# A change to a kernel

A Trainium2 kernel in raw Bass. Each change is traced through the code before it is run; then its result is given, and at the end why.

## The inputs

From the reference program:

~~~python
D_MODEL = 1024
BATCH = 1
SEQ = 256
DEPTH = 2
CHUNK = 64
D_MIX = D_MODEL
D_LRU = D_MIX // 2
LRU_BLOCKS = 8
LRU_BLOCK = D_LRU // LRU_BLOCKS
CONV_WIDTH = 4
LRU_C = 8.0
D_ATTN = D_MIX - D_LRU
HEAD_DIM = 64
N_Q_HEADS = D_ATTN // HEAD_DIM
N_KV_HEADS = 2
Q_PER_KV = N_Q_HEADS // N_KV_HEADS
D_KV = N_KV_HEADS * HEAD_DIM
WINDOW = 128
WINDOW_CHUNKS = WINDOW // CHUNK
BAND = WINDOW_CHUNKS * CHUNK
ROT_DIM = HEAD_DIM // 4
ROPE_THETA = 500000.0
MASK_VALUE = -1e30
OFF_GATE = D_LRU
OFF_Q = 2 * D_LRU
OFF_K = OFF_Q + D_ATTN
OFF_V = OFF_K + D_KV
D_IN = OFF_V + D_KV
D_FF = 2816
N_EXPERTS = 8
TOP_K = 2
D_FF_EXPERT = 2816
MOE_BLOCK = 256
N_DENSE = (DEPTH + 1) // 2
N_MOE = DEPTH // 2
DEEPNORM_ALPHA = (2 * DEPTH) ** 0.25
DEEPNORM_BETA = (8 * DEPTH) ** -0.25
LN_EPS = 1e-5
kernel_name = 'hybrid_rglru_swa_moe_deepnorm'
F32 = jnp.float32
~~~

The reference program's inputs, by name, type and shape:

~~~text
x: float32 [1, 256, 1024]
ln1_g: float32 [2, 1024]
ln1_b: float32 [2, 1024]
w_in: float32 [2, 1024, 1792]
conv_w: float32 [2, 4, 512]
conv_b: float32 [2, 512]
lru_wa: float32 [2, 8, 64, 64]
lru_ba: float32 [2, 512]
lru_wx: float32 [2, 8, 64, 64]
lru_bx: float32 [2, 512]
lru_lambda: float32 [2, 512]
attn_sink: float32 [2, 8]
w_out: float32 [2, 1024, 1024]
ln2_g: float32 [2, 1024]
ln2_b: float32 [2, 1024]
ffn_w_gate: float32 [1, 1024, 2816]
ffn_w_up: float32 [1, 1024, 2816]
ffn_w_down: float32 [1, 2816, 1024]
router_w: float32 [1, 1024, 8]
router_b: float32 [1, 8]
exp_w_gate: float32 [1, 8, 1024, 2816]
exp_w_up: float32 [1, 8, 1024, 2816]
exp_w_down: float32 [1, 8, 2816, 1024]
~~~

## The kernel

This version passes the check below. Parts that the changes do not touch are left out, as marked.

~~~python
from contextlib import ExitStack
import numpy as np
import concourse.bass as bass
from concourse import mybir
F32 = mybir.dt.float32
F32R = mybir.dt.float32r
I32 = mybir.dt.int32
U32 = mybir.dt.uint32
ALU = mybir.AluOpType
ACT = mybir.ActivationFunctionType
AX = mybir.AxisListType.X
P = 128
T = 256
NT = T // P
D = 1024
KT = D // P
DEPTH = 2
DLRU = 512
CT = DLRU // P
# ... lines 20 to 26 left out
FC = 256
NCH = F // FC
NE = 8
# ... lines 30 to 32 left out
PW = 2048
RING = 11
SPLIT = 3
HW = PW // 2
MIXP = 11
FFP = 3 * NCH
STREAM = 2 * MIXP + FFP
NPIECE = STREAM + NE * FFP
# ... lines 41 to 48 left out
T_MID = STEP[("D", NCH - 2)]
SCAT_AFTER = {3: 0, 6: 1}
ACC_AT = {4: 0, 7: 1}
ST_AFTER = 8
ST_AT = 9
# ... lines 54 to 59 stand in the diff
    def __init__(self, eng, sem):
        self.eng, self.sem, self.base, self.k = eng, sem, 0, 0
    def link(self, ins):
        self.k += 1
        ins.then_inc(self.sem, 1)
        self.eng.wait_ge(self.sem, self.base + self.k)
def build(nc, W, x_d, par_d, wbd_d, gb_d, cst_d, rt_d, out_d):
    with ExitStack() as ctx:
        def sb(name, shape, dt=F32):
            return ctx.enter_context(nc.sbuf_tensor(name, shape, dt))
        def sem(name):
            return ctx.enter_context(nc.semaphore(name))
        raw = sb("raw", [P, RING, PW])
# ... lines 73 to 75 left out
        ah = sb("ah", [P, KT * T], F32R)
        al = sb("al", [P, KT * T], F32R)
        hth = sb("hth", [P, NT, FC], F32R)
        htl = sb("htl", [P, NT, FC], F32R)
        ident = sb("ident", [P, P])
# ... lines 81 to 87 left out
        njob_i = sb("njob_i", [P, 1], I32)
        junk = sb("junk", [P, 8])
        with nc.sbuf_tensor("scr", [P, 10384], F32) as scr:
            pass
        rtab = sb("rtab", [P, 3 * P + KT * NE + NE])
# ... lines 93 to 104 stand in the diff
        xgl = al[:, 0:KT * P].rearrange("p (k s) -> p k s", k=KT)
        def region(first, n, pat=None, **kw):
            r = scr[:, first:first + n]
            return r.rearrange(pat, **kw) if pat else r
        wbd = region(0, 1024, pat="p (g c n) -> p g c n", g=2, c=CT)
        avec = region(0, 1024, pat="p (c t) -> p c t", c=CT)
        up = region(1024, 1040, pat="p (c t) -> p c t", c=CT)
        tmp = region(1024, 1024, pat="p (c t) -> p c t", c=CT)
        uc = region(2064, 1024, pat="p (c t) -> p c t", c=CT)
        ri = region(3088, 2048, pat="p (g c t) -> p g c t", g=2, c=CT)
        pt = region(3088, 2048, pat="p (b r q) -> p b r q", b=4, r=4)
        gel = region(5136, 1024, pat="p (c t) -> p c t", c=CT)
# ... lines 117 to 126 left out
        hs = region(0, NT * FC, pat="p (t n) -> p t n", t=NT)
        tri = rtab[:, 0:P]
        ones = rtab[:, P:2 * P]
# ... lines 130 to 140 stand in the diff
        ixf = small(48, 16, "p (t e) -> p t e", t=NT)
        oh = small(64, 32, "p (a t e) -> p a t e", a=2, t=NT)
# ... lines 143 to 150 left out
        hbuf = ((hth[:, :, :], htl[:, :, :]),
                tuple(a[:, 0:NT * FC].rearrange("p (t n) -> p t n", t=NT) for a in (yh, yl)))
# ... lines 153 to 158 stand in the diff
        x_in = [sem(f"x_in{t}") for t in range(NT)]
        ident_in = sem("ident_in")
        cs_in = sem("cs_in")
        par_in = sem("par_in")
# ... lines 163 to 168 stand in the diff
        xTl_rdy = sem("xTl_rdy")
# ... lines 170 to 174 left out
        gelu_rdy = sem("gelu_rdy")
# ... lines 176 to 181 left out
        v_rdy = sem("v_rdy")
        sq_rdy = sem("sq_rdy")
        ylru_rdy = sem("ylru_rdy")
        yh_rdy = sem("yh_rdy")
        yl_rdy = sem("yl_rdy")
# ... lines 187 to 191 left out
        rw_h = sem("rw_h")
        rw_l = sem("rw_l")
        yh_sb = sem("yh_sb")
        xn_h = sem("xn_h")
        xn_l = sem("xn_l")
# ... lines 197 to 204 left out
        h_rdy = sem("h_rdy")
# ... lines 206 to 211 stand in the diff
        mk_rdy = sem("mk_rdy")
# ... lines 213 to 215 left out
        xg_ps = sem("xg_ps")
        xgh_rdy = sem("xgh_rdy")
        xgl_rdy = sem("xgl_rdy")
# ... lines 219 to 223 left out
        dve_step = sem("dve_step")
# ... lines 225 to 233 left out
        @block.sync
# ... lines 235 to 242 stand in the diff
            with sp.Fori(1, rounds) as r:
                for s in range(RING):
                    sp.wait_ge(lo_rdy, r * (2 * RING) + 2 * (s + 1 - RING))
                    sp.dma_start(raw[:, s, :], W[bass.ds(r * RING + s, 1)].rearrange("a p n -> (a p) n")
                                 ).then_inc(raw_in[s], 16)
            sp.wait_ge(tab_rdy, 1)
            njob = sp.value_load(njob_i[0:1, 0:1], min_val=NE, max_val=2 * NE)
            with sp.If(njob > NE):
                with sp.Fori(rounds, njob * (FFP // RING) + STREAM // RING) as r:
                    for s in range(RING):
                        sp.wait_ge(lo_rdy, r * (2 * RING) + 2 * (s + 1 - RING))
                        sp.dma_start(raw[:, s, :],
                                     W[bass.ds(r * RING + (s - NE * FFP), 1)].rearrange("a p n -> (a p) n")
                                     ).then_inc(raw_in[s], 16)
            for s in range(2):
                sp.wait_ge(lo_rdy, njob * (2 * FFP) + 2 * (STREAM + s + 1 - RING))
                sp.dma_start(raw[:, s, :], W[STREAM + s]).then_inc(raw_in[s], 16)
            for t in range(NT):
                for n in range(2):
                    sp.wait_ge(x_rdy, 2 * ((2 * DEPTH - 1) * NT + t) + n + 1)
                    sp.dma_start(out_d[t][:, n * 512:(n + 1) * 512],
                                 acc[:, t, n * 512:(n + 1) * 512]).then_inc(out_done, 16)
            sp.wait_ge(out_done, 16 * 2 * NT)
        @block.gpsimd
        def _(pool):
            pool.dma_start(par[:], par_d).then_inc(par_in, 16)
            pool.dma_start(cs[:], cst_d[:, P:P + 64].rearrange("p (t a n) -> p t a n", t=NT, a=2)).then_inc(cs_in, 16)
            for l in range(DEPTH):
                if l:
# ... lines 272 to 278 stand in the diff
                pool.wait_ge(x_rdy, 2 * NT * (2 * l + 1))
# ... lines 280 to 285 left out
        def _(pe):
            def piece(p, h=1):
                pe.wait_ge(lo_rdy, 2 * p + h + 1)
            def transpose_x(ph, t):
                for g in range(2):
# ... lines 291 to 293 left out
                    else:
                        pe.wait_ge(x_rdy, 2 * (NT * (ph - 1) + t) + g + 1)
                    for k in range(4):
# ... lines 297 to 302 stand in the diff
                nc.tensor.matmul(out, sh, mh, start=first, stop=False, skip_group_check=True)
                nc.tensor.matmul(out, sh, ml, start=False, stop=False, skip_group_check=True)
                return nc.tensor.matmul(out, sl, mh, start=False, stop=last, skip_group_check=True)
            def mixer(l):
                p0 = l * (MIXP + FFP)
# ... lines 308 to 311 left out
                def channels(p, b):
                    piece(p)
                    wh, wl = wslot(p)
                    for c in range(2):
                        for k in range(KT):
                            last = three(bank[:, b, c * T:(c + 1) * T], wh[:, k, c * P:(c + 1) * P],
                                         wl[:, k, c * P:(c + 1) * P], xTh[:, k, :], xTl[:, k, :], k == 0, k == KT - 1)
                            if c and k % 4 == 3:
                                last.then_inc(used, 1)
                def rows(p, b, t, first=False):
                    wh, wl = wslot(p)
                    for k in range(KT):
# ... lines 324 to 329 left out
                        if t == NT - 1 and k % 4 == 3:
                            last.then_inc(used, 1)
                def gates(cp):
                    pe.wait_ge(wbd_in, 16 * (l + 1))
                    pe.wait_ge(uc_rdy, CT * l + 2 * cp + 2)
                    for g in range(2):
                        b = cp if g == 0 else 7 - cp
                        for c in range(2):
# ... lines 338 to 343 stand in the diff
                rows(p0, 2, 0, True)
                if l:
                    transpose_x(2 * l, 1)
                rows(p0, 2, 1, True)
                channels(p0 + 1, 0)
# ... lines 349 to 373 left out
                for b in range(4):
                    t, s = b // 2, b % 2
                    d0 = s * HD
                    if SB[b] == 6:
                        pe.wait_ge(gelu_rdy, 2 * (l + 1))
                    for r in range(4):
# ... lines 380 to 389 left out
                        last = nc.tensor.matmul(dst[64:128, :], qT[d0:d0 + HD, r, (q + 1) * CH:(q + 2) * CH],
                                                kT[d0:d0 + HD, g, (q + 1) * CH:(q + 3) * CH],
# ... lines 392 to 399 stand in the diff
                    pe.wait_ge(p_rdy, 4 * l + b + 1)
                    for r in range(4):
                        last = nc.tensor.transpose(bank[:, SB[b], r * P:(r + 1) * P], pr[:, b, r, :], ident[:])
                    last.then_inc(pt_ps, 1)
                pe.wait_ge(pt_sb, 4 * (l + 1))
                for g in range(NKV):
# ... lines 406 to 412 left out
                                                        start=True, stop=True)
# ... lines 414 to 420 stand in the diff
                    piece(p, k)
                    last = downmm(p % SPLIT, k, act_t(t, k), first and k == 0, last_piece and k == 1, t)
                    if t == NT - 1:
                        last.then_inc(used, 1)
                if last_piece and t == 0:
                    last.then_inc(y0_ps, 1)
            def downmm(slot, k, parts, st, en, t):
# ... lines 428 to 430 left out
                for n in range(2):
                    nc.tensor.matmul(bank[:, 2 + 2 * t + n, :], sh, wh[:, n * 512:(n + 1) * 512], start=st, stop=False,
                                     skip_group_check=True)
# ... lines 434 to 451 left out
            def dense():
                def gate_up_tile(i, half, t):
                    for k in range(4):
                        if k % 2 == 0:
                            piece(MIXP + i, k // 2)
                        last = gate_up((MIXP + i) % SPLIT, half, k, xTh, xTl, t, t)
                        if t == NT - 1 and k % 2:
                            last.then_inc(used, 1)
                def turn_h(c):
                    pe.wait_ge(h_rdy, NT * (c + 1))
# ... lines 462 to 467 stand in the diff
                        split_ready(1, t, half)
                        gate_up_tile(half, half, t)
                for i, (kind, c) in enumerate(FFORDER):
# ... lines 471 to 482 left out
                            gate_up_tile(i, "AB".index(kind), t)
# ... lines 484 to 487 left out
            def gather(b):
# ... lines 489 to 493 left out
                last.then_inc(xg_ps, 1)
            def scatter(t, n, b):
                nc.tensor.matmul(bank[:, b, :], ST[:, t, :], yh[:, n * 512:(n + 1) * 512], start=True, stop=False)
# ... lines 497 to 512 stand in the diff
                nc.tensor.matmul(bank[:, 3, NE:2 * NE], tri, mk[:, 1, :], start=False, stop=True)
# ... lines 514 to 519 stand in the diff
            router()
            pe.wait_ge(S_rdy, 1)
            pe.wait_ge(xn_l, 2)
# ... lines 523 to 525 left out
            njob = pe.value_load(njob_i[0:1, 0:1], min_val=NE, max_val=2 * NE)
            hb, sb0 = NCH, NT * NCH
            with pe.Fori(0, njob) as j:
                def turn_h(c):
# ... lines 530 to 536 stand in the diff
                        pe.wait_ge(lo_rdy, j * (2 * FFP) + (2 * (STREAM + i) + h + 1))
                        if kind == "D":
                            if h == 0:
                                if c == 0:
                                    pe.wait_ge(yl_sb, j + 1)
                                pe.wait_ge(hTl_rdy, j * NCH + (hb + c + 1))
# ... lines 543 to 548 stand in the diff
                        if i == T_MID and h == 0:
                            turn_h(NCH - 1)
# ... lines 551 to 572 left out
                for t in range(NT):
                    scatter(t, n, LB[2 * n + t])
# ... lines 575 to 581 stand in the diff
                nc.scalar.activation(whi[:, p % SPLIT, h * HW:(h + 1) * HW], raw[:, p % RING, h * HW:(h + 1) * HW],
                                     ACT.Copy).then_inc(hi_rdy, 1)
# ... lines 584 to 586 left out
            def split_x(ph, t):
                for g in range(2):
                    act.wait_ge(xT_ps, 4 * ph + 2 * t + g + 1)
                    nc.scalar.activation(xTh[:, 4 * g:4 * g + 4, t * P:(t + 1) * P],
                                         bank[:, xbank(t, g), :].rearrange("p (k t) -> p k t", k=4),
                                         ACT.Copy).then_inc(xTh_rdy, 1)
            def std(ph, split):
                nc.scalar.activation(junk[:, ph:ph + 1], ident[:, 0:1], ACT.Sqrt)
                for t in range(NT):
                    act.wait_ge(var_rdy, NT * ph + t + 1)
# ... lines 597 to 602 stand in the diff
                    act.wait_ge(nsp_rdy, 1)
                    nc.scalar.activation(nsp[:, 2], nsp[:, 1], ACT.Exp, scale=-1.0).then_inc(nsp_e, 1)
# ... lines 605 to 610 left out
                def rows_out(j, b, o):
                    act.wait_ge(used, 2 * (p0 + j + 1))
                    nc.scalar.activation(qkv[:, :, o * 256:(o + 1) * 256],
                                         bank[:, b, :].rearrange("p (t n) -> p t n", t=NT),
                                         ACT.Copy).then_inc(qkv_sb, 1)
# ... lines 616 to 626 left out
                for j in range(2):
                    act.wait_ge(used, 2 * (p0 + j + 2))
                    nc.scalar.activation(up[:, 2 * j:2 * j + 2, TAPS:TAPS + T],
                                         bank[:, j, :].rearrange("p (c t) -> p c t", c=2), ACT.Copy).then_inc(u_sb, 1)
# ... lines 631 to 637 left out
                for c in range(CT):
                    nc.scalar.activation(avec[:, c, :], ri[:, 0, c, :], ACT.Exp, scale=nsp[:, 0, l, c:c + 1])
                for c in range(CT):
# ... lines 641 to 646 stand in the diff
                                         ACT.Copy).then_inc(qT_sb, 1)
# ... lines 648 to 663 stand in the diff
                    for r in range(4):
# ... lines 665 to 671 left out
                for b in range(4):
                    act.wait_ge(pt_ps, 4 * l + b + 1)
                    nc.scalar.activation(pt[:, b], bank[:, SB[b], :].rearrange("p (r q) -> p r q", r=4),
                                         ACT.Copy).then_inc(pt_sb, 1)
                for g in range(2):
                    act.wait_ge(o_ps, 2 * l + g + 1)
                    nc.scalar.activation(xTh[:, 4 + 2 * g:6 + 2 * g, :],
                                         bank[:, g, :].rearrange("p (r t) -> p r t", r=2), ACT.Copy).then_inc(yh_rdy, 1)
                for j in range(3):
# ... lines 681 to 687 stand in the diff
                    act.wait_ge(hT_ps, c + 1)
                    nc.scalar.activation(hbuf[c % 2][0], bank[:, 6:8, 0:FC], ACT.Copy).then_inc(hTh_rdy, 1)
                nc.scalar.activation(junk[:, 4:5], ident[:, 0:1], ACT.Silu)
                for i in range(FFP):
                    if i in H_AT:
                        c = H_AT[i]
                        act.wait_ge(used, 2 * (MIXP + STEP[("B", c)] + 1))
                        if c:
                            act.wait_ge(hT_ps, c)
                        for t in range(NT):
                            nc.scalar.activation(hs[:, t, :], bank[:, t, 0:FC], ACT.Silu).then_inc(silu_rdy, 1)
# ... lines 699 to 704 left out
                std(1, True)
# ... lines 706 to 720 stand in the diff
            hb = NCH
            with act.Fori(0, njob) as j:
                def high_h(c):
                    act.wait_ge(hT_ps, j * NCH + (hb + c + 1))
                    nc.scalar.activation(hth[:, c % 2, :], bank[:, 6, 0:FC], ACT.Copy).then_inc(hTh_rdy, 1)
                nc.scalar.activation(junk[:, 5:6], ident[:, 0:1], ACT.Silu)
                for i in range(FFP):
                    if i == 0:
                        act.wait_ge(used, j * (2 * FFP) + 2 * STREAM)
                        nc.scalar.activation(yh[:], bank[:, 2:4, :].rearrange("p b n -> p (b n)"),
                                             ACT.Copy).then_inc(yh_sb, 1)
                    if i in H_AT:
                        c = H_AT[i]
                        act.wait_ge(used, j * (2 * FFP) + 2 * (STREAM + STEP[("B", c)] + 1))
                        act.wait_ge(hT_ps, j * NCH + (hb + c))
                        nc.scalar.activation(he[:], bank[:, c % 2, 0:FC], ACT.Silu).then_inc(silu_rdy, 1)
# ... lines 737 to 757 left out
        def _(dve):
            chain = Steps(dve, dve_step)
            link = chain.link
            V = nc.vector
            def lo_half(p, h):
                dve.wait_ge(hi_rdy, 2 * p + h + 1)
                V.tensor_tensor(wlo[:, p % SPLIT, h * HW:(h + 1) * HW], raw[:, p % RING, h * HW:(h + 1) * HW],
                                whi[:, p % SPLIT, h * HW:(h + 1) * HW].bitcast(F32), ALU.subtract).then_inc(lo_rdy, 1)
# ... lines 766 to 768 left out
            def split_x(ph, t):
                for g in range(2):
                    dve.wait_ge(xTh_rdy, 4 * ph + 2 * t + g + 1)
                    V.tensor_tensor(xTl[:, 4 * g:4 * g + 4, t * P:(t + 1) * P],
# ... lines 773 to 778 stand in the diff
                    if t == 0:
                        dve.wait_ge(y0_ps, ph + 1)
                    else:
                        dve.wait_ge(used, 2 * last_piece)
                    marks = []
                    for n in range(2):
                        sl = x[:, t, n * 512:(n + 1) * 512]
                        V.scalar_tensor_tensor(sl, sl, ALPHA, bank[:, 2 + 2 * t + n, :], ALU.mult,
                                               ALU.add).then_inc(chain.sem, 1)
# ... lines 788 to 790 left out
                def stats(t, marks):
                    for n in range(2):
                        if marks:
                            dve.wait_ge(chain.sem, marks[n])
                        V.bn_stats(bnst[:, t, n, :], src[:, t, n * 512:(n + 1) * 512]).then_inc(chain.sem, 1)
# ... lines 796 to 799 left out
                def scale(t):
                    dve.wait_ge(gb_in, 16 * (ph + 1))
                    marks = []
                    for n in range(2):
                        sl = src[:, t, n * 512:(n + 1) * 512]
                        V.scalar_tensor_tensor(sl, sl, mv[:, t, 0:1], g2[:, 0, n * 512:(n + 1) * 512],
                                               ALU.subtract, ALU.mult).then_inc(chain.sem, 1)
                        chain.k += 1
                        marks.append(chain.base + chain.k)
                    dve.wait_ge(std_rdy, NT * ph + t + 1)
                    link(V.reciprocal(rstd[:, t:t + 1], rstd[:, t:t + 1]))
                    for n in range(2):
                        sl = src[:, t, n * 512:(n + 1) * 512]
                        dve.wait_ge(chain.sem, marks[n])
                        V.scalar_tensor_tensor(sl, sl, rstd[:, t:t + 1], g2[:, 1, n * 512:(n + 1) * 512],
                                               ALU.mult, ALU.add).then_inc(x_rdy, 1)
# ... lines 816 to 819 left out
                marks = residual(1)
# ... lines 821 to 832 stand in the diff
                link(V.reciprocal(s2, s2))
                link(V.tensor_tensor(s, y, s2, ALU.mult))
                link(V.tensor_tensor(s2, s, s, ALU.mult))
                link(V.tensor_scalar(q, s2, 1.0 / 17.0, 1.0 / 15.0, ALU.mult, ALU.add))
# ... lines 837 to 839 left out
                link(V.tensor_tensor(q, q, s, ALU.mult))
                link(V.tensor_scalar(s, nsp[:, 0], 0.0, 8.0, ALU.max, ALU.mult))
                link(V.scalar_tensor_tensor(q, q, 16.0, s, ALU.mult, ALU.add))
                V.tensor_scalar(nsp[:, 0], q, -1.0, None, ALU.mult).then_inc(nsp_rdy, 1)
# ... lines 844 to 849 stand in the diff
                chain.k += 3
                dve.wait_ge(dve_step, chain.base + chain.k)
                if l == 0:
# ... lines 853 to 855 left out
                    split_x(0, 1)
# ... lines 857 to 862 stand in the diff
                    for tap in range(TAPS):
                        for c in (2 * j, 2 * j + 1):
                            w = pl[:, tap * CT + c:tap * CT + c + 1]
                            src = up[:, c, 1 + tap:1 + tap + T]
                            if tap == 0:
                                V.tensor_scalar(uc[:, c, :], src, w, pl[:, TAPS * CT + c:TAPS * CT + c + 1],
                                                ALU.mult, ALU.add).then_inc(chain.sem, 1)
                                chain.k += 1
                            else:
                                dve.wait_ge(chain.sem, chain.base + chain.k - 1)
                                ins = V.scalar_tensor_tensor(uc[:, c, :], src, w, uc[:, c, :], ALU.mult, ALU.add)
                                if tap == TAPS - 1:
                                    ins.then_inc(uc_rdy, 1)
                                    if c % 2 == 0:
                                        dve.wait_ge(chain.sem, chain.base + chain.k)
                                else:
                                    ins.then_inc(chain.sem, 1)
# ... lines 880 to 901 left out
                link(V.tensor_tensor(ri[:, 1], ri[:, 1], uc[:], ALU.mult))
                dve.wait_ge(at_rdy, l + 1)
                link(V.tensor_tensor(ri[:, 0], avec[:], avec[:], ALU.mult))
# ... lines 905 to 925 stand in the diff
                        link(V.memset(sc[0:CH, :, CH:P], -8.0e30))
                    m = sm[:, 0, 4 * b:4 * b + 4]
                    link(V.tensor_reduce(m, sc, AX, ALU.max))
                    link(V.scalar_tensor_tensor(m, m, 0.125, sink[:, 4 * b:4 * b + 4], ALU.mult, ALU.max))
                    V.tensor_scalar(sm[:, 1, 4 * b:4 * b + 4], m, -1.0, None, ALU.mult).then_inc(s_max, 1)
                V.tensor_tensor(sm[:, 3, :], sink, sm[:, 0, :], ALU.subtract).then_inc(s_max, 1)
                lo(p0 + 9)
                dve.wait_ge(es_rdy, l + 1)
                for b in range(4):
                    dve.wait_ge(s_exp, 4 * l + b + 1)
                    d = sm[:, 2, 4 * b:4 * b + 4]
                    link(V.tensor_tensor(d, d, sm[:, 3, 4 * b:4 * b + 4], ALU.add))
                    link(V.reciprocal(d, d))
# ... lines 939 to 952 stand in the diff
                    dve.wait_ge(hTh_rdy, c + 1)
                    hh, hl = hbuf[c % 2]
                    V.tensor_tensor(hl, bank[:, 6:8, 0:FC], hh.bitcast(F32), ALU.subtract).then_inc(hTl_rdy, 1)
                for i in range(FFP):
                    if i in H_AT:
                        c = H_AT[i]
                        for t in range(NT):
                            dve.wait_ge(silu_rdy, NT * c + t + 1)
                            V.tensor_tensor(hs[:, t, :], hs[:, t, :], bank[:, t, FC:2 * FC], ALU.mult).then_inc(h_rdy, 1)
# ... lines 962 to 973 left out
            V.memset(ps_[:], 4 * BIG).then_inc(dve_step, 1)
# ... lines 975 to 982 stand in the diff
            V.tensor_tensor(tw[:, 0, :], mx8[:, :, 1], mx8[:, :, 0], ALU.subtract).then_inc(tw_in, 1)
# ... lines 984 to 987 left out
            V.tensor_tensor(mk[:], oh[:, 0], oh[:, 1], ALU.add).then_inc(mk_rdy, 1)
# ... lines 989 to 1008 left out
            def one_hot(j):
                link(V.tensor_copy(pc.unsqueeze(2), ps_[:, :, bass.ds(j, 1)]))
                for t in range(NT):
# ... lines 1012 to 1028 stand in the diff
                V.tensor_scalar(acc[:, t, :], x[:, t, :], ALPHA, None, ALU.mult).then_inc(acc0_rdy, 1)
            dve.wait_ge(acc0_rdy, NT)
            dve.wait_ge(tab_rdy, 1)
            njob = dve.value_load(njob_i[0:1, 0:1], min_val=NE, max_val=2 * NE)
# ... lines 1033 to 1035 left out
            with dve.Fori(0, njob) as j:
                chain.base, chain.k = j * LINKS + c0, 0
                def low_h(c):
                    dve.wait_ge(hTh_rdy, j * NCH + (hb + c + 1))
                    V.tensor_tensor(htl[:, c % 2, :], bank[:, 6, 0:FC], hth[:, c % 2, :].bitcast(F32),
                                    ALU.subtract).then_inc(hTl_rdy, 1)
# ... lines 1042 to 1086 left out
def pack_weights(v):
    W = np.empty((NPIECE, P, PW), np.float32)
# ... lines 1089 to 1093 left out
        for i, (kind, c) in enumerate(FFORDER):
# ... lines 1095 to 1118 left out
def kernel(**inputs):
# ... lines 1120 to 1122 left out
    W = pack_weights(v)
# ... lines 1124 to 1164 left out
~~~

## The check

Each version is built for the chip and then run in the instruction-level simulator with its race detector on. The run must end, and the outputs must be finite and agree with the reference within bounds. A version can fail by a data race, a semaphore race, a deadlock, NaN or inf, wrong values, a read of memory that it has not written, or a refusal by the build. The simulator fills memory that was never written with NaN and refuses most reads of bytes that still belong to an earlier tile. The race detector takes semaphore waits and drains, with what follows from them, as order. Queue order serves between TensorE's matmuls and transposes, except in the row-tile case below; on another engine it does not order a compute instruction's write after an earlier compute instruction's read, whatever the distance. It also counts as data races, when nothing orders them, two engines on one PSUM bank and 32-partition quadrant, reads included; two matmuls from different row tiles of one tiling mode into one bank and quadrant; and two Pool instructions in which different Q7 cores both read or both write the same 16 partitions, the cores being counted from each operand's start partition. A wait on an engine's compute instruction covers its earlier compute instructions. Most reads of SBUF or PSUM bytes last written under another tensor's name are refused, padding included.

## Change 1, to the kernel above

~~~diff
--- before.py
+++ after.py
@@ -54,6 +54,7 @@
 S_AT = 11
 GATHER_AFTER = {14: 0, 17: 1}
 XG_AT = FFP - 1
+WARM = {"start": 8, "norm": 18, "rank": 10, "slots": 10}
 CHANW = TAPS * CT + 4 * CT
 PARW = CHANW + 2 * NH
 class Steps:
@@ -93,12 +94,12 @@
         msc = sb("msc", [P, 224])
         S = sb("S", [P, NT, P], F32R)
         ST = sb("ST", [P, NT, P], F32R)
-        yh = sb("yh", [P, D], F32R)
-        yl = sb("yl", [P, D], F32R)
-        he = sb("he", [P, FC])
-        acc = sb("acc", [P, NT, D])
         xnh = sb("xnh", [P, NT, D], F32R)
         xnl = sb("xnl", [P, NT, D], F32R)
+        he = sb("he", [P, FC])
+        yh = sb("yh", [P, D], F32R)
+        acc = sb("acc", [P, NT, D])
+        yl = sb("yl", [P, D], F32R)
         xTh = ah[:, :].rearrange("p (k t) -> p k t", k=KT)
         xTl = al[:, :].rearrange("p (k t) -> p k t", k=KT)
         xgh = ah[:, 0:KT * P].rearrange("p (k s) -> p k s", k=KT)
@@ -130,11 +131,11 @@
         iota = rtab[:, 2 * P:3 * P]
         rw = rtab[:, 3 * P:3 * P + KT * NE]
         rb = rtab[:, 3 * P + KT * NE:]
-        rwh = hth[:, 0, 0:KT * NE]
-        rwl = htl[:, 0, 0:KT * NE]
+        rw2 = hth[:, 0, 0:KT * 2 * NE].rearrange("p (k a e) -> p k a e", k=KT, a=2)
         def small(first, n, pat=None, **kw):
             r = msc[:, first:first + n]
             return r.rearrange(pat, **kw) if pat else r
+        lgs = he
         lg = small(0, 16, "p (t e) -> p t e", t=NT)
         mx8 = small(16, 16, "p (t e) -> p t e", t=NT)
         ix8 = small(32, 16, "p (t e) -> p t e", t=NT)
@@ -153,6 +154,7 @@
         gbx = x[:, :, :]
         bank = ctx.enter_context(nc.psum_tensor("bank", [P, 8, 512], F32))
         raw_in = [sem(f"raw_in{s}") for s in range(RING)]
+        first_in = sem("first_in")
         hi_rdy = sem("hi_rdy")
         lo_rdy = sem("lo_rdy")
         used = sem("piece_used")
@@ -163,6 +165,7 @@
         wbd_in = sem("wbd_in")
         gb_in = sem("gb_in")
         rt_in = sem("rt_in")
+        warm_rdy = sem("warm_rdy")
         x_rdy = sem("x_rdy")
         xT_ps = sem("xT_ps")
         xTh_rdy = sem("xTh_rdy")
@@ -206,6 +209,8 @@
         hT_ps = sem("hT_ps")
         hTh_rdy = sem("hTh_rdy")
         hTl_rdy = sem("hTl_rdy")
+        lgT_ps = sem("lgT_ps")
+        lgT_sb = sem("lgT_sb")
         lg_ps = sem("lg_ps")
         tw_in = sem("tw_in")
         tw_e = sem("tw_e")
@@ -235,8 +240,9 @@
         def _(sp):
             sp.dma_start(x[:, 0, :], x_d[0]).then_inc(x_in[0], 16)
             sp.dma_start(ident[:], cst_d[:, 0:P]).then_inc(ident_in, 16)
-            sp.dma_start(raw[:, 0, :], W[0]).then_inc(raw_in[0], 16)
+            sp.dma_start(raw[:, 0, 0:HW], W[0][:, 0:HW]).then_inc(first_in, 16)
             sp.dma_start(x[:, 1, :], x_d[1]).then_inc(x_in[1], 16)
+            sp.dma_start(raw[:, 0, HW:PW], W[0][:, HW:PW]).then_inc(raw_in[0], 16)
             for s in range(1, RING):
                 sp.dma_start(raw[:, s, :], W[s]).then_inc(raw_in[s], 16)
             rounds = NPIECE // RING
@@ -272,7 +278,7 @@
                     pool.wait_ge(x_rdy, 4 * l * NT)
                 pool.dma_start(scr[:, 0:1024], wbd_d[l]).then_inc(wbd_in, 16)
                 if l == DEPTH - 1:
-                    pool.wait_ge(ylru_rdy, DEPTH)
+                    pool.wait_ge(ylru_rdy, 2 * DEPTH)
                     pool.dma_start(rtab[:], rt_d).then_inc(rt_in, 16)
                 pool.wait_ge(pt_ps, 4 * (l + 1))
                 pool.dma_start(gb.rearrange("p a n -> p (a n)"), gb_d[2 * l]).then_inc(gb_in, 16)
@@ -297,6 +303,10 @@
                         last = nc.tensor.transpose(bank[:, xbank(t, g), k * P:(k + 1) * P],
                                                    x[:, t, (4 * g + k) * P:(4 * g + k + 1) * P], ident[:])
                     last.then_inc(xT_ps, 1)
+            def keep_warm(n, b):
+                for _ in range(n):
+                    nc.tensor.matmul(bank[:, b, :], ah[:, 4 * T:4 * T + P], ah[:, 4 * T:4 * T + 512],
+                                     start=True, stop=True)
             def split_ready(ph, t, g):
                 pe.wait_ge(xTl_rdy, 4 * ph + 2 * t + g + 1)
             def three(out, sh, sl, mh, ml, first, last):
@@ -338,6 +348,11 @@
                             last = nc.tensor.matmul(bank[:, b, c * T:(c + 1) * T], wbd[:, g, 2 * cp + c, :],
                                                     uc[:, 2 * cp + c, :], start=True, stop=True)
                         last.then_inc(gate_ps, 1)
+                if l == 0:
+                    pe.wait_ge(warm_rdy, 1)
+                    keep_warm(WARM["start"], 6)
+                else:
+                    keep_warm(WARM["norm"], 6)
                 transpose_x(2 * l, 0)
                 if l == 0:
                     transpose_x(0, 1)
@@ -392,8 +407,8 @@
                                                 start=True, stop=True)
                     last.then_inc(s_ps, 1)
                 pe.wait_ge(gelu_rdy, 2 * l + 1)
-                pe.wait_ge(yl_rdy, 3 * l + 1)
                 for j in range(2):
+                    pe.wait_ge(yl_rdy, 4 * l + j + 1)
                     for t in range(NT):
                         down(p0 + 7 + j, heads(j), j == 0, False, t)
                 for b in range(4):
@@ -414,7 +429,7 @@
                     last.then_inc(o_ps, 1)
                 for t in range(NT):
                     for j in range(2, 4):
-                        pe.wait_ge(yl_rdy, 3 * l + j)
+                        pe.wait_ge(yl_rdy, 4 * l + j + 1)
                         down(p0 + 7 + j, heads(j), False, j == 3, t)
             def down(p, act_t, first, last_piece, t):
                 for k in range(2):
@@ -462,6 +477,7 @@
                     if c:
                         pe.wait_ge(hTl_rdy, c)
                     transpose_h(lambda t, k: hs[:, t, k * P:(k + 1) * P], NT)
+                keep_warm(WARM["norm"], 6)
                 for t in range(NT):
                     transpose_x(1, t)
                     for half in range(2):
@@ -497,16 +513,24 @@
                 nc.tensor.matmul(bank[:, b, :], ST[:, t, :], yl[:, n * 512:(n + 1) * 512], start=False,
                                  stop=True).then_inc(sc_ps, 1)
             def router():
+                keep_warm(WARM["norm"], 6)
                 for t in range(NT):
                     transpose_x(3, t)
                     split_ready(3, t, 1)
                     if t == 0:
                         pe.wait_ge(rw_l, 1)
                     for k in range(KT):
-                        e8 = slice(k * NE, (k + 1) * NE)
-                        last = three(bank[:, 2, t * NE:(t + 1) * NE], xTh[:, k, t * P:(t + 1) * P],
-                                     xTl[:, k, t * P:(t + 1) * P], rwh[:, e8], rwl[:, e8], k == 0, k == KT - 1)
-                    last.then_inc(lg_ps, 1)
+                        nc.tensor.matmul(bank[0:2 * NE, 2, t * P:(t + 1) * P], rw2[:, k].rearrange("p a e -> p (a e)"),
+                                         xTh[:, k, t * P:(t + 1) * P], start=k == 0, stop=False, skip_group_check=True)
+                        last = nc.tensor.matmul(bank[0:NE, 2, t * P:(t + 1) * P], rw2[:, k, 0, :],
+                                                xTl[:, k, t * P:(t + 1) * P], start=False, stop=k == KT - 1,
+                                                skip_group_check=True)
+                    last.then_inc(lgT_ps, 1)
+                for t in range(NT):
+                    pe.wait_ge(lgT_sb, t + 1)
+                    nc.tensor.transpose(bank[:, 3, 3 * NE + 2 * t * NE:3 * NE + 2 * (t + 1) * NE],
+                                        lgs[0:2 * NE, t * P:(t + 1) * P], ident[0:2 * NE, 0:2 * NE]).then_inc(lg_ps, 1)
+                keep_warm(WARM["rank"], 4)
                 pe.wait_ge(mk_rdy, 1)
                 nc.tensor.matmul(bank[:, 3, 0:NE], tri, mk[:, 0, :], start=True, stop=True)
                 nc.tensor.matmul(bank[:, 3, NE:2 * NE], ones, mk[:, 0, :], start=True, stop=False)
@@ -514,6 +538,7 @@
                 nc.tensor.matmul(bank[:, 3, 2 * NE:3 * NE], ones, mk[:, 0, :], start=True, stop=False)
                 nc.tensor.matmul(bank[:, 3, 2 * NE:3 * NE], ones, mk[:, 1, :], start=False,
                                  stop=True).then_inc(pos_ps, 1)
+                keep_warm(WARM["slots"], 4)
             mixer(0)
             dense()
             mixer(1)
@@ -530,7 +555,6 @@
                     pe.wait_ge(h_rdy, j * NCH + (sb0 + c + 1))
                     pe.wait_ge(hTl_rdy, j * NCH + (hb + c))
                     transpose_h(lambda t, k: he[:, k * P:(k + 1) * P], 1)
-                pe.wait_ge(xgl_rdy, j + 1)
                 for i, (kind, c) in enumerate(FFORDER):
                     slot = (STREAM + i) % SPLIT
                     for h in range(2):
@@ -543,6 +567,8 @@
                             last = downmm(slot, h, (hth[:, c % 2, h * P:(h + 1) * P], htl[:, c % 2, h * P:(h + 1) * P]),
                                           c == 0 and h == 0, c == NCH - 1 and h == 1, 0)
                         else:
+                            if c == 0 and h == 0:
+                                pe.wait_ge(xgl_rdy, 2 * j + ("AB".index(kind) + 1))
                             for k in (2 * h, 2 * h + 1):
                                 last = gate_up(slot, "AB".index(kind), k, xgh, xgl, 0, c % 2)
                         last.then_inc(used, 1)
@@ -575,7 +601,9 @@
         @block.scalar
         def _(act):
             def hi_half(p, h):
-                if h == 0:
+                if p == 0 and h == 0:
+                    act.wait_ge(first_in, 16)
+                elif p == 0 or h == 0:
                     act.wait_ge(raw_in[p % RING], 16 * (p // RING + 1))
                 if p >= SPLIT:
                     act.wait_ge(used, 2 * (p - SPLIT) + h + 1)
@@ -597,6 +625,12 @@
                     nc.scalar.activation(rstd[:, t:t + 1], mv[:, t, 1:2], ACT.Sqrt).then_inc(std_rdy, 1)
                     if split:
                         split_x(ph + 1, t)
+                    if ph == 2:
+                        act.wait_ge(x_rdy, 2 * (2 * NT + t + 1))
+                        nc.scalar.activation(xnh[:, t, :], x[:, t, :], ACT.Copy).then_inc(xn_h, 1)
+                        act.wait_ge(lgT_ps, t + 1)
+                        nc.scalar.activation(lgs[0:2 * NE, t * P:(t + 1) * P], bank[0:2 * NE, 2, t * P:(t + 1) * P],
+                                             ACT.Copy).then_inc(lgT_sb, 1)
             def mixer(l):
                 p0 = l * (MIXP + FFP)
                 if l == 0:
@@ -641,6 +675,14 @@
                     last = nc.scalar.activation(tmp[:, c, :], ri[:, 0, c, :], ACT.Tanh, scale=nsp[:, 1, l, c:c + 1])
                 last.then_inc(at_rdy, 1)
                 hi(p0 + 8)
+                def gelu(j):
+                    act.wait_ge(used, 2 * (p0 + 6 + j))
+                    nc.scalar.activation(gel[:, 2 * j:2 * j + 2, :],
+                                         bank[:, 5 + j, :].rearrange("p (c t) -> p c t", c=2),
+                                         ACT.Gelu_apprx_tanh).then_inc(gelu_rdy, 1)
+                act.wait_ge(v_rdy, l + 1)
+                nc.scalar.activation(ri[:, 0], tmp[:], ACT.Sqrt).then_inc(sq_rdy, 1)
+                gelu(0)
                 for b in range(2):
                     act.wait_ge(qT_ps, 3 * l + b + 1)
                     nc.scalar.activation(qT[:, 2 * b:2 * b + 2, :], bank[:, 3 + b, :].rearrange("p (r t) -> p r t", r=2),
@@ -648,16 +690,13 @@
                 act.wait_ge(qT_ps, 3 * l + 3)
                 nc.scalar.activation(kT[:, :, CH:CH + T], bank[:, 2, :].rearrange("p (g t) -> p g t", g=NKV),
                                      ACT.Copy).then_inc(qT_sb, 1)
-                act.wait_ge(v_rdy, l + 1)
-                nc.scalar.activation(ri[:, 0], tmp[:], ACT.Sqrt).then_inc(sq_rdy, 1)
-                for j in range(2):
-                    act.wait_ge(used, 2 * (p0 + 6 + j))
-                    nc.scalar.activation(gel[:, 2 * j:2 * j + 2, :],
-                                         bank[:, 5 + j, :].rearrange("p (c t) -> p c t", c=2),
-                                         ACT.Gelu_apprx_tanh).then_inc(gelu_rdy, 1)
-                act.wait_ge(ylru_rdy, l + 1)
                 act.wait_ge(used, 2 * (p0 + 7))
-                nc.scalar.activation(ah[:, 0:CT * T], tmp[:].rearrange("p c t -> p (c t)"), ACT.Copy).then_inc(yh_rdy, 1)
+                for g in range(2):
+                    act.wait_ge(ylru_rdy, 2 * l + g + 1)
+                    nc.scalar.activation(xTh[:, 2 * g:2 * g + 2, :], tmp[:, 2 * g:2 * g + 2, :],
+                                         ACT.Copy).then_inc(yh_rdy, 1)
+                    if g == 0:
+                        gelu(1)
                 hi(p0 + 9)
                 for b in range(4):
                     act.wait_ge(s_max, 5 * l + b + 1)
@@ -681,7 +720,8 @@
                     hi(p0 + 10 + j)
                 if l == DEPTH - 1:
                     act.wait_ge(rt_in, 16)
-                    nc.scalar.activation(rwh, rw, ACT.Copy).then_inc(rw_h, 1)
+                    nc.scalar.activation(rw2[:, :, 0, :], rw.rearrange("p (k e) -> p k e", k=KT),
+                                         ACT.Copy).then_inc(rw_h, 1)
                 std(2 * l, True)
             def dense():
                 def high_h(c):
@@ -706,15 +746,13 @@
             mixer(0)
             dense()
             mixer(1)
-            for t in range(NT):
-                act.wait_ge(x_rdy, 2 * (2 * NT + t + 1))
-                nc.scalar.activation(xnh[:, t, :], x[:, t, :], ACT.Copy).then_inc(xn_h, 1)
             act.wait_ge(tw_in, 1)
             nc.scalar.activation(tw[:, 1, :], tw[:, 0, :], ACT.Exp).then_inc(tw_e, 1)
             def split_rows(j):
-                act.wait_ge(xg_ps, 2 * j + 2)
-                nc.scalar.activation(xgh, bank[:, 4:6, :].rearrange("p b (k s) -> p (b k) s", k=4),
-                                     ACT.Copy).then_inc(xgh_rdy, 1)
+                for b in range(2):
+                    act.wait_ge(xg_ps, 2 * j + (b + 1))
+                    nc.scalar.activation(xgh[:, 4 * b:4 * b + 4], bank[:, 4 + b, :].rearrange("p (k s) -> p k s", k=4),
+                                         ACT.Copy).then_inc(xgh_rdy, 1)
             split_rows(0)
             act.wait_ge(tab_rdy, 1)
             njob = act.value_load(njob_i[0:1, 0:1], min_val=NE, max_val=2 * NE)
@@ -773,6 +811,9 @@
                                     bank[:, xbank(t, g), :].rearrange("p (k t) -> p k t", k=4),
                                     xTh[:, 4 * g:4 * g + 4, t * P:(t + 1) * P].bitcast(F32),
                                     ALU.subtract).then_inc(xTl_rdy, 1)
+            def low_x(t):
+                dve.wait_ge(xn_h, t + 1)
+                V.tensor_tensor(xnl[:, t, :], x[:, t, :], xnh[:, t, :].bitcast(F32), ALU.subtract).then_inc(xn_l, 1)
             def norm(ph, last_piece):
                 src, g2 = (acc, gbx) if ph == 3 else (x, gb)
                 def residual(t):
@@ -821,12 +862,17 @@
                 split_x(ph + 1, 0)
                 stats(1, marks)
                 scale(1)
+                if ph == 2:
+                    low_x(0)
                 split_x(ph + 1, 1)
+                if ph == 2:
+                    low_x(1)
             def softplus():
                 dve.wait_ge(par_in, 16)
                 lam = par[:, :, TAPS * CT + 3 * CT:TAPS * CT + 4 * CT]
                 link(V.tensor_scalar(nsp[:, 0], lam, -1.0, None, ALU.mult))
                 V.tensor_tensor(nsp[:, 1], nsp[:, 0], lam, ALU.max).then_inc(nsp_rdy, 1)
+            def softplus_series():
                 dve.wait_ge(nsp_e, 1)
                 y, s, s2, q = nsp[:, 2], nsp[:, 3], nsp[:, 4], nsp[:, 1]
                 link(V.tensor_scalar(s2, y, 2.0, None, ALU.add))
@@ -844,6 +890,8 @@
             def mixer(l):
                 p0 = l * (MIXP + FFP)
                 pl = par[:, l, :]
+                if l == 0:
+                    V.memset(ah[:, 4 * T:4 * T + 512].bitcast(F32), 0.0).then_inc(warm_rdy, 1)
                 V.memset(up[:, :, 0:TAPS], 0.0).then_inc(dve_step, 1)
                 V.memset(kT[:, :, 0:CH], 0.0).then_inc(dve_step, 1)
                 V.memset(ve[CH:P, 0, :], 0.0).then_inc(dve_step, 1)
@@ -857,6 +905,8 @@
                     lo_half(0, 1)
                     lo(1)
                 lo(p0 + 2)
+                if l == 0:
+                    softplus_series()
                 lo(p0 + 3)
                 for j in range(2):
                     dve.wait_ge(u_sb, 2 * l + j + 1)
@@ -905,21 +955,27 @@
                 V.scalar_tensor_tensor(tmp.rearrange("p c t -> p (c t)"), ri[:, 0].rearrange("p c t -> p (c t)"), 1.0,
                                        tmp.rearrange("p c t -> p (c t)"), ALU.add, ALU.mult).then_inc(v_rdy, 1)
                 lo(p0 + 8)
+                def low_y(g):
+                    dve.wait_ge(yh_rdy, 4 * l + g + 1)
+                    V.tensor_tensor(xTl[:, 2 * g:2 * g + 2, :], tmp[:, 2 * g:2 * g + 2, :],
+                                    xTh[:, 2 * g:2 * g + 2, :].bitcast(F32), ALU.subtract).then_inc(yl_rdy, 1)
                 dve.wait_ge(sq_rdy, l + 1)
                 link(V.tensor_tensor(ri[:, 1], ri[:, 1], ri[:, 0], ALU.mult))
-                for c in range(CT):
-                    V.tensor_tensor_scan(tmp[:, c, :], avec[:, c, :], ri[:, 1, c, :], 0.0, ALU.mult,
-                                         ALU.add).then_inc(chain.sem, 1)
-                    chain.k += 1
-                dve.wait_ge(chain.sem, chain.base + chain.k)
-                dve.wait_ge(gelu_rdy, 2 * (l + 1))
-                V.tensor_tensor(tmp[:], tmp[:], gel[:], ALU.mult).then_inc(ylru_rdy, 1)
+                for g in range(2):
+                    for c in (2 * g, 2 * g + 1):
+                        V.tensor_tensor_scan(tmp[:, c, :], avec[:, c, :], ri[:, 1, c, :], 0.0, ALU.mult,
+                                             ALU.add).then_inc(chain.sem, 1)
+                        chain.k += 1
+                    if g:
+                        low_y(0)
+                    dve.wait_ge(chain.sem, chain.base + chain.k)
+                    dve.wait_ge(gelu_rdy, 2 * l + g + 1)
+                    V.tensor_tensor(tmp[:, 2 * g:2 * g + 2, :], tmp[:, 2 * g:2 * g + 2, :], gel[:, 2 * g:2 * g + 2, :],
+                                    ALU.mult).then_inc(ylru_rdy, 1)
                 sink = pl[:, CHANW:CHANW + 16]
                 for b in range(4):
                     if b == 1:
-                        dve.wait_ge(yh_rdy, 3 * l + 1)
-                        V.tensor_tensor(al[:, 0:CT * T], tmp[:].rearrange("p c t -> p (c t)"),
-                                        ah[:, 0:CT * T].bitcast(F32), ALU.subtract).then_inc(yl_rdy, 1)
+                        low_y(1)
                     sc = bank[:, SB[b], :].rearrange("p (r k) -> p r k", r=4)
                     dve.wait_ge(s_ps, 4 * l + b + 1)
                     if b < 2:
@@ -939,14 +995,15 @@
                     V.tensor_tensor(pr[:, b], pr[:, b], d.unsqueeze(2).broadcast_to([P, 4, P]),
                                     ALU.mult).then_inc(p_rdy, 1)
                 for g in range(2):
-                    dve.wait_ge(yh_rdy, 3 * l + 2 + g)
+                    dve.wait_ge(yh_rdy, 4 * l + 3 + g)
                     V.tensor_tensor(xTl[:, 4 + 2 * g:6 + 2 * g, :], bank[:, g, :].rearrange("p (r t) -> p r t", r=2),
                                     xTh[:, 4 + 2 * g:6 + 2 * g, :].bitcast(F32), ALU.subtract).then_inc(yl_rdy, 1)
                 for j in range(3):
                     lo(p0 + 10 + j)
                 if l == DEPTH - 1:
                     dve.wait_ge(rw_h, 1)
-                    V.tensor_tensor(rwl, rw, rwh.bitcast(F32), ALU.subtract).then_inc(rw_l, 1)
+                    V.tensor_tensor(rw2[:, :, 1, :], rw.rearrange("p (k e) -> p k e", k=KT),
+                                    rw2[:, :, 0, :].bitcast(F32), ALU.subtract).then_inc(rw_l, 1)
                 norm(2 * l, p0 + MIXP)
             def dense():
                 def low_h(c):
@@ -975,8 +1032,9 @@
             chain.k += 2
             dve.wait_ge(dve_step, chain.base + chain.k)
             dve.wait_ge(lg_ps, NT)
-            link(V.tensor_tensor(lg[:], bank[:, 2, 0:2 * NE].rearrange("p (t e) -> p t e", t=NT),
-                                 rb.unsqueeze(1).broadcast_to([P, NT, NE]), ALU.add))
+            parts = bank[:, 3, 3 * NE:7 * NE].rearrange("p (t a e) -> p t a e", t=NT, a=2)
+            link(V.tensor_tensor(lg[:], parts[:, :, 1], rb.unsqueeze(1).broadcast_to([P, NT, NE]), ALU.add))
+            link(V.tensor_tensor(lg[:], parts[:, :, 0], lg[:], ALU.add))
             for t in range(NT):
                 link(V.max(mx8[:, t, :], lg[:, t, :]))
                 link(V.max_index(ix8[:, t, :].bitcast(U32), mx8[:, t, :], lg[:, t, :]))
@@ -1012,17 +1070,15 @@
                     ins = V.tensor_scalar(S[:, t, :], iota, pc[:, t:t + 1], None, ALU.is_equal)
                 ins.then_inc(S_rdy, 1)
             def split_rows(j):
-                dve.wait_ge(xgh_rdy, j + 1)
-                V.tensor_tensor(xgl, bank[:, 4:6, :].rearrange("p b (k s) -> p (b k) s", k=4), xgh.bitcast(F32),
-                                ALU.subtract).then_inc(xgl_rdy, 1)
+                for b in range(2):
+                    dve.wait_ge(xgh_rdy, 2 * j + (b + 1))
+                    V.tensor_tensor(xgl[:, 4 * b:4 * b + 4], bank[:, 4 + b, :].rearrange("p (k s) -> p k s", k=4),
+                                    xgh[:, 4 * b:4 * b + 4].bitcast(F32), ALU.subtract).then_inc(xgl_rdy, 1)
             def add_up(count, t, n, b):
                 dve.wait_ge(sc_ps, count)
                 sl = acc[:, t, n * 512:(n + 1) * 512]
                 V.scalar_tensor_tensor(sl, bank[:, b, :], wc[:, t:t + 1], sl, ALU.mult, ALU.add).then_inc(acc_rdy, 1)
             one_hot(0)
-            for t in range(NT):
-                dve.wait_ge(xn_h, t + 1)
-                V.tensor_tensor(xnl[:, t, :], x[:, t, :], xnh[:, t, :].bitcast(F32), ALU.subtract).then_inc(xn_l, 1)
             tables()
             split_rows(0)
             for t in range(NT):
~~~

### Trace

1. The diff in order, facts only.
- `WARM`: matmul counts 8, 18, 10, 10.
- SBUF order: `xnh`, `xnl`, `he`, `yh`, `acc`, `yl` over the released `scr`.
- `rw2` in `hth` replaces `rwh`/`rwl`; `lgs = he`.
- Semaphores `first_in`, `warm_rdy`, `lgT_ps`, `lgT_sb`.
- Piece 0 is loaded in halves; Pool's `ylru_rdy` threshold doubles.
- `keep_warm`: banks 6 and 4, reading `ah[:, 1024:1536]`.
- `yl_rdy`, `yh_rdy` become four per layer, `ylru_rdy` two.
- The router produces transposed logits in bank 2, then transposes them into bank 3.
- `xgl_rdy`/`xgh_rdy` become two per job; the wait moves to A0 and B0.
- ACT: sqrt and gelu(0) move before the qT copies; the `xnh` copy moves into `std(2)`. DVE: softplus is split, scans go in pairs, `low_x` moves into `norm(2)`.

2. Piece 0. Half 0 waits `first_in` 16. Half 1 takes the `elif` arm and waits `raw_in[0]` 16. The reload of slot 0 at r=1 waits `lo_rdy` 22+2*(1-11)=2, so both halves have been read. Later thresholds 16*(p//11+1) still see one `raw_in[0]` increment per round. Closed.

3. Start warm-up. Who writes `ah[:, 1024:1536]` first? The DVE memset does, under the name `ah`, then `warm_rdy`, which PE waits for. ACT overwrites k=4..7 only after `xT_ps` 2, an increment later than the warm-up in PE order. The memset is fp32 through a bitcast and the matmul reads F32R: zero is exact. The Trainium skill does not say whether a producer dtype is checked.

4. Bank 6 in the norm warm-ups. Before `dense()` and `router()`, PE has waited `pt_sb` 4*(l+1), which ends the pt reads, and for bank 6 `gelu_rdy` 2*(l+1). Down sums and residual reads use banks 2..5. Before mixer(1), bank 6 last held hT; D10 needs the low split, whose DVE read follows ACT's high copy. D's wait in `dense` is in left-out lines, but its operands require it. The operand `ah` is rewritten only after later `xT_ps` increments. No second engine meets bank 6.

5. Mixer counts. For l=1: `yh_rdy` runs to 5, 6 (low_y waits 4+g+1), then 7, 8 (4+3+g). `yl_rdy` waits are 5, 6 and then 7, 8. `ylru_rdy` waits are 3, 4, and Pool waits 4. That last increment follows both scan pairs, so `avec` at 0..1024 is dead when `rtab` (0..456) lands.

6. Can ACT's new order deadlock? gelu(0) waits `used` 2*(p0+6). The preceding `hi(p0+8)` already waited 2*(p0+5)+1+1, the same value. `v_rdy` needs `at_rdy`, given earlier, and no qT. Then ACT waits 2*(p0+7), and piece p0+6 needs only already split weights; any qT dependence is met. ylru g=0 needs gelu count 2l+1. ACT copies the first half, does gelu(1), and DVE's `low_y(0)` followed by gelu 2l+2 proceeds. The PE score on bank 6 waits gelu 2l+2, which depends on no score. No cycle.

7. Overlap in that loop: ACT reads `tmp[0:2]` while scans write `tmp[2:4]`; disjoint. ACT writes `xTh[2:4]` while PE reads `xTh[0:2]`; disjoint. Down j=0 writes banks 2..5 after qT evacuation and gelu 2l+1, which frees bank 5.

8. Softplus. The series waits `nsp_e` after lo(p0+2). ACT's Exp needs `nsp_rdy` 1, issued in the first part. The final `nsp_rdy` is needed only for scaling `ri`, so the later place supplies it in time; ACT's exact wait is left out.

9. Router, bank 2: does PE's t=1 write meet ACT's t=0 read in quadrant 0? PE waits `xTl_rdy` 4*3+2+1+1=16. That needs `xTh_rdy` 16, which ACT gives in split_x(3,1), after its t=0 `lgs` copy in program order. Ordered. Could this hang? ACT waits `lgT_ps` 1 before std t=1; that needs `rw_l`, given before the norm, and DVE's split_x(3,0), before `scale(1)`. No cycle.

10. Values. At k=0 the 16-row matmul starts the group, covering rows 0..15; the 8-row one adds xl·rwh to rows 0..7. By the Trainium skill's PSUM page, start clears bits and not data, so t=1's start keeps t=0's finished sums. Rows 8..15 hold xh·rwl. The transposes land in bank 3 columns 24..40 and 40..56, matching `3 * NE:7 * NE`, t then a. DVE adds a=1 with `rb`, then a=0, each instruction with one PSUM input. PE next writes bank 3 after `mk_rdy`, later than those reads. `rw2` uses 128 of 256 columns. The lgs transpose has K=16 with a 16x16 identity.

11. Bank 4 warm-ups follow split_ready(3,1,1), which covers DVE's residual reads of 4 and 5. `xgh` is `ah[:, 0:1024]`, disjoint from the warm operand.

12. `xn`: ACT at t=0 waits `x_rdy` 2*5=10, t=1 waits 12. DVE's low_x(0) needs `xn_h` 1, given before ACT's `lgT_ps` wait. The reads of `x` precede the acc seed on DVE.

13. Layout, in floats from `scr`: rtab 0..456, msc 680, S 936, ST 1192, xnh 3240, xnl 5288, he 5544, yh 6568, acc 8616, yl 9640. In `std(2)` and `norm(2)` the new writes cover 1192..5544: tmp, uc, ri/pt and the low part of gel, all dead then. `gb` is live, but its DMA waits only `pt_ps`, while ACT still writes pt at 3088..5136; it is not in that range. Could `gb` lie across `yh[:, 0:512]` (5544..6056) or `yl[:, 0:512]` (8616..9128), written in `dense()` while Pool fills it? The line defining `gb` is left out. Space between 6056 and 8616 suffices for its 2048 floats; no printed line shows a clash. Memsets of `up`, `kT` and `ve` run in each mixer.

14. MoE split. A0 waits 2j+1, B0 waits 2j+2: 1,2 at j=0; 11,12 at j=5; 31,32 at j=15. The halves are k 0..3 from bank 4 and 4..7 from bank 5. The early write of xgh[0:4] happens at i=32, after ACT's wait on `used` for B10, which covers all xgh reads. Bank 5 is not rewritten before B0, since the next scatter follows step 3.

15. Weighing. No printed line leads to a failure. The riskiest new access is ACT's bank 2 read beside PE's next tile, closed by split_ready(3,1,1) over ACT's program order. What remains open is the unseen `gb` offset against the moved `yh` and `yl`, then the bitcast memset. The forecast is a pass.

Verdict before the run: it passes the check (chance of passing: 77 in 100).

### Result

The version passed the check.

## Why change 1 passed

A near version failed with a data race:

~~~text
RaceCondition: Single-core race (core 0)
READ(scr) without proper synchronization with prior op WRITE(xnh) which is Activation instruction #277, but this READ is only synchronized with Activation instructions through #276.
Prior Instruction I-4147 : ACT Activation wait:S[x_rdy]>=10 out=[dt.float32r@xnh_set:[[2048, 128], [1, 1024]]] in=[dt.float32@x_set:[[2048, 128], [1, 1024]], 0, 1, 0] func=ActivationFunctionType.Copy  update:S[xn_h]++1
[cut]
~~~

From that version to this one:

~~~diff
--- before.py
+++ after.py
@@ -95,10 +95,10 @@
         S = sb("S", [P, NT, P], F32R)
         ST = sb("ST", [P, NT, P], F32R)
-        yh = sb("yh", [P, D], F32R)
-        yl = sb("yl", [P, D], F32R)
-        he = sb("he", [P, FC])
-        acc = sb("acc", [P, NT, D])
         xnh = sb("xnh", [P, NT, D], F32R)
         xnl = sb("xnl", [P, NT, D], F32R)
+        he = sb("he", [P, FC])
+        yh = sb("yh", [P, D], F32R)
+        acc = sb("acc", [P, NT, D])
+        yl = sb("yl", [P, D], F32R)
         xTh = ah[:, :].rearrange("p (k t) -> p k t", k=KT)
         xTl = al[:, :].rearrange("p (k t) -> p k t", k=KT)
~~~

`std(2, True)` now copies tile 0 of `x` into `xnh` after `x_rdy` 10. That wait covers DVE's `scale(0)` but not `scale(1)`, which still reads gamma and beta through `gb`. The tensors declared after `scr` reuse its bytes, so the declaration order decides what the early copy overwrites.

Counted in floats from the start of `scr`, the passing order puts `xnh` at 1192 to 3240, `xnl` at 3240 to 5288 and `he` at 5288 to 5544. These are bytes of `tmp`, `uc`, `ri`/`pt` and the start of `gel`, finished by then.

The near order put `xnh` at 5544 to 7592, so tile 0 landed on 5544 to 6568. The message shows the write waiting on `x_rdy` 10 and a read of `scr` ordered only through Activation #276, one short of that copy. The reader is cut off; it is likely DVE's `scale(1)` reading `gb`, whose offset is not printed. Only the declaration order differs, so the order is what removes the race.

Before the change the near order was safe because both copies stood after `std(2)`. Its `split_x(3, 1)` waits `xT_ps` 16, hence `x_rdy` 12, which follows every read in `scale(1)`. The rule, two accesses to the same bytes, one of them a write, need an ordering, comes from the check and the message.

On a chip. No chip run of this version is shown, and a pass in the simulator leaves that open.

The trace in hindsight. The forecast was right. Step 13 decided it: it laid out the new order and kept the early copies inside 1192 to 5544, away from `gb`. It did not name `scale(1)` as the reader that is still live at `x_rdy` 10, and step 15 ranked the bank 2 read as riskier. 

Step 13 rested on the unprinted `gb` offset; step 14's placement of the early split at i=32, step 4's wait for D10 and step 8's ACT wait rested on left-out lines. The pass settles, for the simulator, the doubt about `gb` against `yh` and `yl` and the one about the bitcast memset feeding F32R matmuls.

To carry over. When a write is moved earlier into memory shared with a released scratch tensor, compute its byte range and check every reader there that its new wait does not cover, here the second tile's scale against a copy that waits only for the first tile.
